# A change to a kernel

A Trainium2 kernel in raw Bass. Each change is traced through the code before it is run; then its result is given, and at the end why.

## The inputs

From the reference program:

~~~python
D_MODEL = 1024
BATCH = 1
SEQ = 256
DEPTH = 2
SGU_CHUNK = 128
SGU_GROUPS = 4
SGU_WIDTH = 512
SGU_GROUP_W = SGU_WIDTH // SGU_GROUPS
SSM_WIDTH = 512
SSM_GROUP = 16
SSM_GROUPS = SSM_WIDTH // SSM_GROUP
SSM_STATE = 64
DT_MIN = 0.001
DT_MAX = 0.1
ATT_HEADS = 8
HEAD_DIM = 64
ATT_WIDTH = ATT_HEADS * HEAD_DIM
MOBA_BLOCK = 256
MOBA_TOPK = 3
Q_CHUNK = 128
N_BRANCH = 3
IN_COLS = 2 * SGU_WIDTH + SSM_WIDTH + 3 * ATT_WIDTH + N_BRANCH * D_MODEL
D_FF = -(-8 * D_MODEL // (3 * 256)) * 256
DN_ALPHA = (2 * DEPTH) ** 0.25
DN_BETA = (8 * DEPTH) ** -0.25
LN_EPS = 1e-5
NEG_INF = -1e30
DEPTH_2 = 1
CTX_LEN = 256
GRID_W = 64
H_M = 8
D_HM = 64
W_M = H_M * D_HM
H_R = 8
D_HR = 64
W_R = H_R * D_HR
MIX_W = W_M + W_R
W_LORA = 64
A_LORA = 64
G_LORA = 128
CONV_K = 3
CONV_CH = 2 * W_M + 3 * W_R
SECTION_WIDTHS = (W_M, W_M, W_R, W_R, W_R, W_M, W_M, 4 * H_M, W_LORA, W_LORA, A_LORA, G_LORA)
IN_COLS_2 = sum(SECTION_WIDTHS)
CHUNK = 64
N_GROUPS = 4
E_PER_GROUP = 8
def setup_inputs(seed=0):
    out = dict(first_inputs(seed))
    for name, value in second_inputs(seed + 1).items():
        if name != "x":
            out[name + "_2"] = value
    return out
def setup_inputs(seed=0):
    import zlib
    import numpy as np
    out = dict(_drawn_inputs(seed))
    spreads = {}
    factors = {'sgu_ln_g': 5.478,
     'sgu_ln_b': 7.02,
     'sgu_b': 4.491,
     'ssm_lambda_re': 64.0,
     'ssm_lambda_im': 28.896,
     'ssm_log_dt': 27.24,
     'ssm_b_re': 37.44,
     'ssm_b_im': 35.856,
     'ssm_c_re': 23.56,
     'ssm_c_im': 30.296,
     'glu_b': 25.149,
     'm_bias_i_2': 3.523,
     'm_norm_w_2': 3.095,
     'r_kk_2': 35.754,
     'r_ka_2': 3.331,
     'r_norm_w_2': 3.056,
     'r_norm_b_2': 14.485,
     'ln2_b_2': 2.823,
     'rt_g_b_2': 4.578,
     'rt_e_b_2': 12.711}
    for name, (base, spread) in spreads.items():
        noise = np.random.default_rng([zlib.crc32(name.encode()), seed]).standard_normal(out[name].shape)
        drawn = base * np.exp(spread * noise) if base else spread * noise
        out[name] = jnp.asarray(drawn.astype(out[name].dtype))
    for name, factor in factors.items():
        out[name] = (out[name] * factor).astype(out[name].dtype)
    return out
~~~

## The kernel

This version passes the check below. Parts that the changes do not touch are left out, as marked.

~~~python
import math
from contextlib import ExitStack
import numpy as np
import concourse.bass as bass
from concourse import mybir
ALU = mybir.AluOpType
ACT = mybir.ActivationFunctionType
AX_X = mybir.AxisListType.X
F32 = mybir.dt.float32
P = 128
D = 1024
DC = D // P
# ... lines 13 to 15 left out
BANK = 512
BANKS = 8
# ... lines 18 to 31 left out
SLOT = 4096
# ... lines 33 to 36 left out
DMAS = {"w13": 2, "pair_in": 2}
PAIR_SLOTS = 4
# ... lines 39 to 46 left out
    keys = [("xT", q) for q in range(4)] + [("vec", 0), ("wT", 0), ("CT", 0), ("CT", 1)]
# ... lines 48 to 83 left out
class Tickets:
    def __init__(self, phases, pick, n, counted=lambda ph, key: 1):
        self.at, base = {}, [0] * n
        for ph in phases:
# ... lines 88 to 98 left out
            base = [x + ph.times * y for x, y in zip(base, per)]
    def value(self, key, it, ago=0):
# ... lines 101 to 103 left out
class Chain:
    def __init__(self, sem, base=0, it=0, per=0):
        self.sem, self.base, self.it, self.per, self.n = sem, base, it, per, 0
    def count(self):
        self.n += 1
        return self.it * self.per + (self.base + self.n)
    def end(self, times=1):
        assert times == 1 or self.per == self.n, f"a run of the body has {self.n} steps"
        return self.base + times * self.n
class Kit:
    def __init__(self, nc, ctx, phases, events):
        self.closes = {g: u for ph in phases for g, u in ph.closes.items()}
        self.banks = Tickets(phases, lambda ph: ph.groups, BANKS)
        self.fills = Tickets(phases, lambda ph: ph.groups, BANKS, lambda ph, key: key not in ph.closes)
        ring = [ph for ph in phases if ph.name != "pairs"]
        pairs = [ph for ph in phases if ph.name == "pairs"]
        self.ring = Tickets(ring, lambda ph: ph.units, SLOTS)
        self.landings = Tickets(ring, lambda ph: ph.units, SLOTS, lambda ph, key: DMAS.get(key[0], 1))
        own = Tickets(pairs, lambda ph: ph.units, PAIR_SLOTS)
        self.ring.at |= {key: (SLOTS + b, first, per) for key, (b, first, per) in own.at.items()}
        own = Tickets(pairs, lambda ph: ph.units, PAIR_SLOTS, lambda ph, key: DMAS.get(key[0], 1))
        self.landings.at |= {key: (SLOTS + b, first, per) for key, (b, first, per) in own.at.items()}
        sem = lambda name: ctx.enter_context(nc.semaphore(name))
        self.bank_filled = [sem(f"bank{b}_filled") for b in range(BANKS)]
        self.bank_drained = [sem(f"bank{b}_drained") for b in range(BANKS)]
        self.slot_landed = [sem(f"slot{s}_landed") for s in range(SLOTS + PAIR_SLOTS)]
        self.slot_used = [sem(f"slot{s}_used") for s in range(SLOTS + PAIR_SLOTS)]
        self.sync_steps, self.tensor_steps = sem("sync_steps"), sem("tensor_steps")
        self.per = dict(events)
        self.sem = {name: sem(name) for name in events}
        self.psum = ctx.enter_context(nc.psum_tensor("psum", [P, BANKS, BANK], F32))
# ... lines 135 to 140 stand in the diff
        if key in self.closes:
            return self.ring.value(self.closes[key], it, ago)[1] + 1
        return self.fills.value(key, it, ago)[1]
    def empty(self, key):
        return self.bank_drained[self.banks.at[key][0]]
    def empty_count(self, key, it=0):
        return self.banks.value(key, it)[1]
    def drained_count(self, key, it=0, ago=0):
        return self.banks.value(key, it, ago)[1] + 1
    def used_up(self, key):
        return self.slot_used[self.ring.at[key][0]]
    def free_count(self, key, it=0):
# ... lines 153 to 155 left out
    def landed_count(self, key, it=0):
# ... lines 157 to 162 left out
    def count(self, name, it=0, n=None):
        unit = 16 if name.startswith("dma_") else 1
        n = self.per[name] if n is None else n
        return it * (self.per[name] * unit) + n * unit
# ... lines 167 to 172 left out
def layer_sync(sp, K, A):
    with sp.Fori(0, DEPTH) as l:
        one = bass.ds(l, 1)
        def par(dst, src, name="dma_params"):
# ... lines 177 to 184 left out
        for nat, src in ((K.b_nat_re, A["ssm_b_re"]), (K.b_nat_im, A["ssm_b_im"])):
# ... lines 186 to 188 left out
        for nat, src in ((K.c_nat_re, A["ssm_c_re"]), (K.c_nat_im, A["ssm_c_im"])):
# ... lines 190 to 199 left out
        src = {"glu_w": A["glu_w"], "w_a": A["w_branch_a"], "w_b": A["w_branch_b"], "w_c": A["w_branch_c"]}
        for kind, c in filter(None, layer_units()):
# ... lines 202 to 211 left out
            elif kind == "w_out":
                if c == 0:
                    sp.wait_ge(K.empty(("y", 3)), K.drained_count(("y", 3), l))
                    sp.sem_inc(K.sync_steps, 1)
                    for i, vec in enumerate((A["ln1_g"], A["ln1_b"], A["ln2_g"], A["ln2_b"])):
                        sp.dma_start(K.ln_rows[:, i, :], vec[one, :].broadcast_to([P, D])).then_inc(K.sem["dma_ln"], 16)
# ... lines 218 to 232 left out
def layer_tensor(pe, K):
# ... lines 234 to 236 left out
    pairs = cols(T)
    with pe.Fori(0, DEPTH) as l:
# ... lines 239 to 277 left out
        bank = K.bank(("vec", 0))
# ... lines 279 to 282 left out
        bank = K.bank(("wT", 0))
# ... lines 284 to 298 left out
        for i, nat in enumerate((K.bbar_re, K.bbar_im)):
            pe.wait_ge(K.empty(("BT", i)), K.empty_count(("BT", i), l))
# ... lines 301 to 303 left out
            ins.then_inc(K.full(("BT", i)), 1)
        project("q", 3)
        def state_inputs(n):
            b, j0 = n // 2, 2 * (n % 2)
            if n == 0:
                for i in range(2):
                    pe.wait_ge(K.empty(("BT", i)), K.drained_count(("BT", i), l))
# ... lines 311 to 434 left out
        banks = {(tt, hf): K.bank(("f2", tt, hf)) for tt in range(TT) for hf in range(2)}
# ... lines 436 to 450 left out
def layer_scalar(act, K):
    with act.Fori(0, DEPTH) as l:
        def drain(key, dst, fn=ACT.Copy, src=lambda bank: bank, **kw):
            act.wait_ge(K.full(key), K.full_count(key, l))
            act.activation(dst, src(K.bank(key)), fn, **kw).then_inc(K.empty(key), 1)
        pairs = lambda bank: bank.rearrange("p (k n) -> p k n", k=2)
        for q in range(4):
            drain(("xT", q), K.xT[:, 2 * q:2 * q + 2, :], src=pairs)
# ... lines 459 to 464 left out
        for i in range(2):
            drain(("ssm", i), K.zssm[:, 2 * i:2 * i + 2, :], src=pairs)
# ... lines 467 to 472 left out
        for i in range(2):
            drain(("u", i), K.uT[:, 2 * i:2 * i + 2, :], ACT.Gelu_apprx_tanh, src=pairs)
        for i, dst in enumerate((K.bT_re, K.bT_im)):
            act.wait_ge(K.full(("BT", i)), K.full_count(("BT", i), l))
# ... lines 477 to 479 left out
            ins.then_inc(K.empty(("BT", i)), 1)
        act.wait_ge(K.sem["v_var"], K.count("v_var", l))
        act.activation(K.v_std, K.v_mv[:, :, 1], ACT.Sqrt).then_inc(K.sem["v_std"], 1)
        for i in range(2):
            drain(("q", i), K.qT[:, 2 * i:2 * i + 2, :], src=pairs)
# ... lines 485 to 492 left out
        K.link_act = Chain(K.act_done, 0, l, ACT_LINKS)
        rotation(0)
        rotation(1)
        for i in range(2):
            drain(("k", i), K.kT[:, 2 * i:2 * i + 2, :], src=pairs)
        for tt in range(TT):
            drain(("av", tt), K.av[:, tt, :])
        for n in range(HEADS):
# ... lines 501 to 508 left out
            for g in GATES_WITH[n]:
                drain(("gate", g), K.gates[:, 2 * g:2 * g + 2, :], ACT.Sigmoid, src=pairs)
# ... lines 511 to 529 left out
        for q in range(4):
            drain(("x1T", q), K.xT[:, 2 * q:2 * q + 2, :], src=pairs)
# ... lines 532 to 538 left out
def layer_gpsimd(pool, K):
    with pool.Fori(0, DEPTH) as l:
        link = Chain(K.pool_done, 0, l, POOL_LINKS)
# ... lines 542 to 546 left out
        def angles(n):
# ... lines 548 to 550 left out
            pool.tensor_tensor(out, K.token.unsqueeze(1).broadcast_to([P, 2, T]),
                                    K.sv[:, 3, 2 * n:2 * n + 2].unsqueeze(2).broadcast_to([P, 2, T]), ALU.mult).then_inc(link.sem, 1)
# ... lines 553 to 590 left out
def layer_vector(dve, K):
    with dve.Fori(0, DEPTH) as l:
        link = Chain(K.dve_done, 0, l, 0)
        link.per = K.dve_links
        V, sv = K.vec, K.sv
        tt_op, ts_op = dve.tensor_tensor, dve.tensor_scalar
        dve.wait_ge(K.sem["dma_params"], K.count("dma_params", l))
        dve.tensor_copy(K.vrows[64:64 + ST, :].rearrange("t (g p) -> t g p", g=2),
                                 K.dtrow[64:64 + ST, :].unsqueeze(2).broadcast_to([ST, 2, 64])).then_inc(K.sem["dt_row"], 1)
# ... lines 600 to 663 left out
        def stats(src, mv, st, n):
            for i in range(n):
                dve.bn_stats(st[:, i, :], src[:, i * BANK:(i + 1) * BANK]).then_inc(link.sem, 1)
# ... lines 667 to 669 left out
            dve.bn_aggr(mv, st[:, 0:n, :].rearrange("p a b -> p (a b)")).then_inc(link.sem, 1)
# ... lines 671 to 744 left out
        pairs = lambda bank: bank.rearrange("p (k n) -> p k n", k=2)
# ... lines 746 to 764 left out
        def norm(name, key, row, last):
# ... lines 766 to 775 left out
            for tt in range(TT):
# ... lines 777 to 787 left out
                elif tt == TT - 1:
                    ins.then_inc(K.sem[last], 1)
# ... lines 790 to 793 left out
        for c in range(FFN_UNITS):
            dve.wait_ge(K.empty(("f1", c)), K.drained_count(("f1", c), l))
            dve.wait_ge(K.full(("f3", c)), K.full_count(("f3", c), l))
            tt_op(K.hT[:, 2 * c:2 * c + 2, :], pairs(K.silu[:, c % 2, :]), pairs(K.bank(("f3", c))), ALU.mult).then_inc(K.empty(("f3", c)), 1)
        norm("x2", "f2", 2, "x_in")
        link.end(DEPTH)
S_ALL = 2 * T
SB = S_ALL // P
HH = 8
ZS = 2
Z0 = 32
CH = 64
HP = HH // 2
# ... lines 807 to 821 left out
    keys = [("bvec", 0)]
# ... lines 823 to 842 left out
CHUNKS = S_ALL // CH
LAT = T // CH
def wkv_groups():
    keys = []
    for c in range(CHUNKS + 1):
# ... lines 848 to 852 left out
        for z in range(ZS):
            if c < CHUNKS:
                keys += [("t1", c, z), ("t2", c, z)]
            if c > LAT:
                keys += [("y", c - 1, z)]
            if 0 < c < CHUNKS:
                keys += [("st", c - 1, z)]
        if c == CHUNKS:
            break
        for n in range(1, LEVELS + 1):
            for z in range(ZS):
                if n < LEVELS:
                    keys += [("pw", n, c, z)]
                if n > 1:
                    keys += [("iv", n, c, z)]
# ... lines 868 to 874 stand in the diff
    keys = [(k, hp) for k in ("ym", "yv") for hp in range(HP)] + [("g1", i) for i in range(2)]
    keys += [("out2", tt, hf) for hf in range(2) for tt in range(TT)] + [("h2T", q) for q in range(4)]
    keys += [("rt", tt) for tt in range(TT)] + [("h2", tt, hf) for tt in range(TT) for hf in range(2)]
    return keys + [("g2", i) for i in range(2)] + [("pos", tt) for tt in range(TT)]
def tail_closes():
# ... lines 880 to 890 left out
    keys = [("in", 0), ("xg", 0), ("xg", 1), ("hidT", 0), ("in", 1), ("down", 0), ("hidT", 1), ("putT", 0), ("down", 1)]
# ... lines 892 to 951 left out
def mid_tensor(pe, K):
    ident = K.ident
    def product(out, pairs_, last=None):
        for i, (a, b) in enumerate(pairs_):
            ins = pe.matmul(out, a, b, start=i == 0, stop=i == len(pairs_) - 1)
        if last:
            ins.then_inc(K.full(last), 1)
# ... lines 959 to 962 left out
    bank = K.bank(("bvec", 0))
# ... lines 964 to 1004 left out
    bank = K.bank(("lw", 0))
    product(bank, [(w[:, kc, 32:160], K.hsT[:, kc, :]) for kc in range(DC)], ("lw", 0))
    pe.wait_ge(K.empty(("la", 0)), K.empty_count(("la", 0)))
    bank = K.bank(("la", 0))
    product(bank[0:64, :], [(w[:, kc, 160:224], K.hsT[:, kc, :]) for kc in range(DC)], ("la", 0))
    pe.wait_ge(K.empty(("lg", 0)), K.empty_count(("lg", 0)))
    bank = K.bank(("lg", 0))
# ... lines 1012 to 1034 left out
        bank = K.bank(("al", c))
# ... lines 1036 to 1045 left out
        bank = K.bank(("gl", i))
# ... lines 1047 to 1055 left out
        bank = K.bank(("ss", c))
# ... lines 1057 to 1062 left out
        bank = K.bank(("mv", i))
# ... lines 1064 to 1068 left out
        bank = K.bank(("bs", i))
# ... lines 1070 to 1072 left out
    bank = K.bank(("gT", 0))
    n = Z0 + HH
    for i in range(SB):
        ins = pe.transpose(bank[:, i * n:(i + 1) * n], K.g_row[0:n, i * P:(i + 1) * P], ident[0:n, 0:n])
# ... lines 1077 to 1084 left out
        bank = K.bank(("bG", h))
# ... lines 1086 to 1099 left out
        bank = K.bank(("em", hp))
# ... lines 1101 to 1125 left out
        bank = K.bank((mean, hp))
# ... lines 1127 to 1130 left out
        bank = K.bank((var, hp))
# ... lines 1132 to 1137 left out
def mid_scalar(act, K):
    link = Chain(K.act_done, K.act_base)
    def drain(key, dst, fn=ACT.Copy, n=BANK, parts=slice(None), src=lambda b: b, **kw):
# ... lines 1141 to 1169 left out
        ins = act.activation(K.row_t[r, :], K.row_t[r, :], ACT.Ln, bias=1.0)
# ... lines 1171 to 1174 left out
    def centre(name, i, base, dst, n):
        act.wait_ge(K.full((name, i)), K.full_count((name, i)))
        bank = K.bank((name, i))
        if n == 1:
            act.activation(dst[:, i, :], bank, ACT.Copy, scale=K.taps[:, 4, base + i:base + i + 1]).then_inc(K.sem[name + "_center"], 1)
            return
        for j in range(2):
            c = 2 * i + j
            act.activation(dst[:, c, :], bank[:, j * T:(j + 1) * T], ACT.Copy,
                                    scale=K.taps[:, 4, base + c:base + c + 1]).then_inc(K.sem[name + "_center"], 1)
# ... lines 1185 to 1216 left out
    for h in range(HH):
        for z in range(ZS):
            n = 2 * h + z
            act.wait_ge(K.sem["expo_in"], K.count("expo_in", 0, n + 1))
            act.activation(K.st[:, h % 2, z, :, :], K.st[:, h % 2, z, :, :], ACT.Exp).then_inc(K.sem["expo"], 1)
# ... lines 1222 to 1237 left out
def mid_gpsimd(pool, K):
    link = Chain(K.pool_done, K.pool_base)
# ... lines 1240 to 1255 left out
        at = 0 if z == 0 else CH - 1
# ... lines 1257 to 1260 left out
    for z in range(ZS):
        pool.tensor_copy(K.pick[:, z], K.ident[:, Z0 * z:Z0 * z + HH].unsqueeze(2).broadcast_to([P, HH, P])).then_inc(link.sem, 1)
        pool.wait_ge(link.sem, link.count())
    pool.sem_inc(K.sem["pick"], 1)
    for h in range(HH):
        for z in range(ZS):
            n = 2 * h + z
            pool.wait_ge(K.sem["expo"], K.count("expo", 0, n + 1))
            st = K.st[:, h % 2, z, SB // 2:, :]
# ... lines 1270 to 1272 left out
    K.pool_base = link.base + link.n
def mid_vector(dve, K):
    link = Chain(K.dve_done, K.dve_base)
    tt_op, ts_op, stt = dve.tensor_tensor, dve.tensor_scalar, dve.scalar_tensor_tensor
# ... lines 1277 to 1285 left out
    bank = K.bank(("bvec", 0))
# ... lines 1287 to 1305 left out
        bank = K.bank(("mod", m))
# ... lines 1307 to 1313 left out
        ins = dve.tensor_copy(K.gate_w[:, :, Z0 * k:Z0 * k + HH], w[:, :, lo:lo + HH])
    ins.then_inc(K.sem["gate_w"], 1)
    dve.wait_ge(K.full(("lif", 0)), K.full_count(("lif", 0)))
    bank = K.bank(("lif", 0))
# ... lines 1318 to 1320 left out
        ins = ts_op(K.lf_row[r, :], bank[f, :], K.bias_f[f, :], None, ALU.add)
# ... lines 1322 to 1345 left out
        ins = tt_op(K.neg_m[r, :], K.neg_G[r, :], b[r, T:], ALU.subtract)
# ... lines 1347 to 1351 left out
    def conv(name, key, dst, c, base, lat_only):
        dve.wait_ge(K.full(key), K.full_count(key))
        bank = K.bank(key)
# ... lines 1355 to 1358 left out
        last = None
        for dy, dx in conv_taps():
            w = K.taps[:, 3 * (dy + 1) + dx + 1, base + c:base + c + 1]
            for ctx in ((False,) if lat_only or dy else (False, True)):
                if last is not None:
                    last.then_inc(link.sem, 1)
# ... lines 1365 to 1371 left out
                last = stt(out=o, in0=i, scalar=w, in1=o, op0=ALU.mult, op1=ALU.add)
# ... lines 1373 to 1396 left out
    for c in range(4):
        last = conv("rr", ("rr", c // 2), K.r_T, c, 8, True)
        if c % 2 == 0:
            last.then_inc(link.sem, 1)
            dve.wait_ge(link.sem, link.count())
        else:
            last.then_inc(K.empty(("rr", c // 2)), 1)
# ... lines 1404 to 1410 left out
    for c in range(4):
        last = conv("mk", ("mk", c), K.km, c, 4, False)
        last.then_inc(K.empty(("mk", c)), 1)
# ... lines 1414 to 1427 left out
    for c in range(4):
        last = conv("mq", ("mq", c // 2), K.qm, c, 0, True)
        if c % 2 == 0:
            last.then_inc(link.sem, 1)
            dve.wait_ge(link.sem, link.count())
        else:
            last.then_inc(K.empty(("mq", c // 2)), 1)
# ... lines 1435 to 1438 left out
        bank = K.bank(("bs", i)).rearrange("p (k n) -> p k n", k=2)
# ... lines 1440 to 1446 left out
        bank = K.bank(("bG", h))
# ... lines 1448 to 1490 left out
        ins = tt_op(K.mixed[:, hp, :], K.mixed[:, hp, :], K.mixed_gate[:, hp, :], ALU.mult)
# ... lines 1492 to 1496 left out
    K.dve_base = link.base + link.n
def head_norm_vector(dve, K, link, mean, var, centred, v, std, src, eps):
# ... lines 1499 to 1510 left out
    for hp in range(HP - 2, HP):
# ... lines 1512 to 1517 left out
    dve.wait_ge(link.sem, link.count())
def chunk_at(c, z):
    first = (c // LAT) * T
    return first + (c % LAT) * CH if z == 0 else first + T - CH - (c % LAT) * CH
def turn_of(c, z):
# ... lines 1523 to 1540 stand in the diff
            pe.wait_ge(K.empty(key), K.drained_count(key))
    def inner(c, z):
        t, lat = K.wkv[z], c >= LAT
        pe.wait_ge(K.sem["hats"], turn_of(c, z))
        kr = t.decayed(c, lat)
        each(("mr", c, z), 2 if lat else 1, (t.b, kr))
        each(("m", c, z), 1, (t.decayed(c, False)[:, :, 0, :], t.b))
        each(("nr", c, z), 2 if lat else 1, (t.k, kr))
    def turned(c, z):
# ... lines 1550 to 1564 stand in the diff
        z_now, zt_now = now[:, :, 0, :], now[:, :, 1, :]
        if n == 1:
            drained(("mr", c, z), ("m", c, z))
        else:
            drained(("pw", n - 1, c, z))
# ... lines 1570 to 1589 stand in the diff
        each(("nv", c, z), 1, (t.nk[:, :, 0, :], t.own(c, VT)))
    def solved(c, z):
        t = K.wkv[z]
        drained(("iv", LEVELS, c, z), ("nv", c, z))
        each(("wu", c, z), 2, (t.inv, t.own(c, KRT, 2)))
    def moved(c, z):
        t = K.wkv[z]
        drained(("wu", c, z), ("t1", c, z))
        if c == CHUNKS - 1:
            each(("gr", c, z), 1, (t.wu[:, :, 0, :], t.own(c, RB)))
        elif c >= LAT:
            each(("gr", c, z), 2, (t.wu[:, :, 0, :], t.own(c, RB, 2)))
        else:
            each(("gr", c, z), 1, (t.wu[:, :, 0, :], t.own(c, BT)))
    def outputs(c, z):
        t = K.wkv[z]
        u0, vt = t.wu[:, :, 1, :], t.own(c, VT)
        if c > 0:
            drained(("gr", c, z), ("st", c - 1, z))
# ... lines 1609 to 1620 stand in the diff
                inner(c, z)
            if c > 1:
                moved(c - 1, z)
        for z in range(ZS):
            if c < CHUNKS:
                turned(c, z)
            if c > 0:
                outputs(c - 1, z)
        if c == CHUNKS:
# ... lines 1630 to 1638 left out
def wkv_scalar(act, K):
    def decay(c, z):
        t = K.wkv[z]
        if c > 0:
            act.wait_ge(K.full(("t2", c - 1, z)), K.full_count(("t2", c - 1, z)))
        if c > 1:
            act.wait_ge(K.empty(("st", c - 2, z)), K.drained_count(("st", c - 2, z)))
        at = chunk_at(c, z)
        cum = K.cum[:, z, :, at:at + CH]
        one = 1 if z == 0 else 0
        act.activation(t.p[:, c % 2, :, one:one + CH], cum, ACT.Exp, scale=-DECAY_SCALE)
        act.activation(t.p_inv, cum, ACT.Exp, scale=DECAY_SCALE).then_inc(K.sem["decay"], 1)
    def copy(key, dst, src):
        act.wait_ge(K.full(key), K.full_count(key))
        act.activation(dst, src, ACT.Copy).then_inc(K.empty(key), 1)
    act.wait_ge(K.sem["wkv_tiles"], K.count("wkv_tiles"))
    for z in range(ZS):
        decay(0, z)
# ... lines 1657 to 1681 stand in the diff
        p = t.p[:, c % 2]
        before, upto = (p[:, :, 0:CH], p[:, :, 1:CH + 1]) if z == 0 else (p[:, :, 1:CH + 1], p[:, :, 0:CH])
        kr = t.decayed(c, True)
        tt_op(kr[:, :, 0, :], K.kh[:, :, at:at + CH], before, ALU.mult)
        if c >= LAT:
            tt_op(kr[:, :, 1, :], K.r_T[:, :, at - T:at - T + CH], upto, ALU.mult)
        tt_op(t.kb, K.k_and_a[:, :, :, at:at + CH], t.p_inv.unsqueeze(1).broadcast_to([P, 2, HP, CH]), ALU.mult).then_inc(K.sem["hats"], 1)
    def inner(c, z):
        t, lat = K.wkv[z], c >= LAT
# ... lines 1691 to 1700 stand in the diff
        t, lat = K.wkv[z], c >= LAT
# ... lines 1702 to 1708 stand in the diff
        if c == CHUNKS - 1:
            out, add, n = t.gr[:, :, 0:1, :], t.r_and_one(c)[:, :, 0:1, :], 1
        elif c >= LAT:
# ... lines 1712 to 1735 stand in the diff
            dve.wait_ge(K.sem["inv_start"], turn_of(c, z))
# ... lines 1737 to 1743 stand in the diff
        for z in range(ZS):
            if c < CHUNKS:
                inner(c, z)
            if c > 1:
                moved(c - 1, z)
        if c < CHUNKS:
            for z in range(ZS):
                pairs(c, z)
        if c > 0:
            for z in range(ZS):
                outputs(c - 1, z)
        if c == CHUNKS:
            break
        for n in range(2, LEVELS + 1):
            for z in range(ZS):
# ... lines 1759 to 1764 stand in the diff
    pool.wait_ge(link.sem, link.count())
    pool.affine_select(out=K.earlier, in_=K.earlier, compare_op=ALU.is_gt, fill=0.0, base=0, pattern=[[1, P]],
                       channel_multiplier=-1).then_inc(link.sem, 1)
    pool.wait_ge(link.sem, link.count())
    pool.memset(K.masks.rearrange("p z n t -> p (z n t)"), 1.0).then_inc(link.sem, 1)
    pool.wait_ge(link.sem, link.count())
    pool.memset(K.one, 0.0).then_inc(link.sem, 1)
    pool.wait_ge(link.sem, link.count())
    for r in HEAD_ROWS:
        for z in range(ZS):
            sign = 1 if z == 0 else -1
            for n, compare in enumerate((ALU.is_gt, ALU.is_ge)):
                m = K.masks[r, z, n, :]
                pool.affine_select(out=m, in_=m, compare_op=compare, fill=0.0, base=0, pattern=[[sign, CH]],
# ... lines 1779 to 1783 left out
    pool.iota(K.rank, pattern=[[-1, EXPERTS]], base=EXPERTS, channel_multiplier=0, allow_small_or_imprecise_dtypes=True).then_inc(link.sem, 1)
    pool.wait_ge(link.sem, link.count())
    pool.wait_ge(K.sem["h_m_done"], K.count("h_m_done"))
    for t in K.wkv:
        pool.tensor_copy(t.kr[:, :, 4, :], K.one.unsqueeze(1).broadcast_to([P, HP, CH])).then_inc(link.sem, 1)
# ... lines 1789 to 1791 left out
    K.pool_base = link.base + link.n
# ... lines 1793 to 1807 left out
        src = A["w_ada_2"] if kind == "ada" else A["w_out_2"]
# ... lines 1809 to 1811 left out
def tail_tensor(pe, K):
# ... lines 1813 to 1836 left out
        bank = K.bank(("h2T", q)).rearrange("p (k n) -> p k n", k=2)
# ... lines 1838 to 1845 left out
    for tt in range(TT):
        pe.wait_ge(K.empty(("rt", tt)), K.empty_count(("rt", tt)))
        bank = K.bank(("rt", tt))
# ... lines 1849 to 1851 left out
        pe.matmul(out, K.ones[0:1, :], K.rt_bias[0:1, :], start=False, stop=True).then_inc(K.full(("rt", tt)), 1)
# ... lines 1853 to 1866 left out
        ins = pe.matmul(out, K.earlier, K.chosen[:, tt, :], start=tt == 0, stop=True)
# ... lines 1868 to 1872 left out
def tail_scalar(act, K):
# ... lines 1874 to 1882 left out
        bank = K.bank(("h2T", q))
# ... lines 1884 to 1892 left out
    for tt in range(TT):
        for hf in range(2):
# ... lines 1895 to 1897 left out
            act.activation(half, bank, ACT.Copy).then_inc(K.empty(("h2", tt, hf)), 1)
# ... lines 1899 to 1908 left out
        ins = dve.tensor_tensor(x, x, K.ln2_rows[:, row + 1, :], ALU.add)
# ... lines 1910 to 1921 left out
def tail_vector(dve, K):
    link = Chain(K.dve_done, K.dve_base)
    tt_op, ts_op, stt = dve.tensor_tensor, dve.tensor_scalar, dve.scalar_tensor_tensor
    col = lambda name, i=0, n=1: K.vec2[:, VROWS[name][0] + i:VROWS[name][0] + i + n]
    for z in range(ZS):
        dve.wait_ge(K.empty(("y", CHUNKS - 1, z)), K.drained_count(("y", CHUNKS - 1, z)))
    dve.sem_inc(K.sem["y_ready"], 4)
    dve.tensor_copy(K.c_rows, K.c_col[:, :, 0:1].broadcast_to([P, DC, P])).then_inc(K.sem["c_rows"], 1)
# ... lines 1930 to 1971 left out
    K.dve_base = link.base + link.n
def route(dve, K, link, tt):
    tt_op, ts_op, stt = dve.tensor_tensor, dve.tensor_scalar, dve.scalar_tensor_tensor
    dve.wait_ge(K.full(("rt", tt)), K.full_count(("rt", tt)))
    bank = K.bank(("rt", tt))
# ... lines 1977 to 1999 left out
    tt_op(eight(le), eight(le), t[:, G:2 * G].unsqueeze(2).broadcast_to([P, G, PER_GROUP]), ALU.add).then_inc(link.sem, 1)
# ... lines 2001 to 2020 left out
def plan(dve, K, link):
    tt_op, ts_op, stt = dve.tensor_tensor, dve.tensor_scalar, dve.scalar_tensor_tensor
# ... lines 2023 to 2031 left out
    dve.tensor_tensor_scan(ends, K.ones[:, 0:EXPERTS], blocks, 0.0, ALU.mult, ALU.add).then_inc(link.sem, 1)
# ... lines 2033 to 2047 left out
    for tt in range(TT):
# ... lines 2049 to 2051 left out
        for k in range(TOP):
            tt_op(t, K.chosen[:, tt, :], K.rt_hot[:, tt, 1 + k, :], ALU.mult).then_inc(link.sem, 1)
            dve.wait_ge(link.sem, link.count())
            dve.tensor_reduce(K.place[:, tt, k:k + 1], t, AX_X, ALU.add).then_inc(link.sem, 1)
# ... lines 2056 to 2143 left out
def pair_scalar(act, K):
    blocks = block_count(act, K)
    for q in range(2):
        act.wait_ge(K.full(("first", q)), K.full_count(("first", q)))
        act.activation(K.xg[:, 4 * q:4 * q + 4, :], by_pair(K.bank(("first", q))), ACT.Copy).then_inc(K.empty(("first", q)), 1)
    with act.Fori(0, PAIRS) as i, act.If(i * 2 < blocks):
# ... lines 2150 to 2153 left out
        def hidden_turned(j):
            act.wait_ge(K.full(("hidT", j)), K.full_count(("hidT", j), i))
            bank = K.bank(("hidT", j))[:, 0:EC * PLACES].rearrange("p (k n) -> p k n", k=EC)
            act.activation(K.p_hidT[:, j], bank, ACT.Copy).then_inc(K.empty(("hidT", j)), 1)
        def out_low(j):
            act.wait_ge(K.full(("down", j)), K.full_count(("down", j), i))
            act.activation(K.p_out[j * PLACES:(j + 1) * PLACES, 0, :], K.bank(("down", j))[0:PLACES, :], ACT.Copy).then_inc(
# ... lines 2161 to 2164 left out
        for q in range(2):
            act.wait_ge(K.full(("xg", q)), K.full_count(("xg", q), i))
            act.activation(K.xg[:, 4 * q:4 * q + 4, :], by_pair(K.bank(("xg", q))), ACT.Copy).then_inc(K.empty(("xg", q)), 1)
# ... lines 2168 to 2170 left out
        act.activation(K.put_T.rearrange("p a b -> p (a b)"), K.bank(("putT", 0))[:, 0:T], ACT.Copy).then_inc(K.empty(("putT", 0)), 1)
# ... lines 2172 to 2175 left out
        ins = dve.tensor_scalar(K.hit[:, tt, 0, :], slots, K.place[:, tt, 0:1], None, ALU.is_equal)
# ... lines 2177 to 2179 left out
        ins = dve.scalar_tensor_tensor(out=K.chosen_at[:, tt, :], in0=slots, scalar=K.place[:, tt, 1:2], in1=K.hit[:, tt, 0, :],
                                       op0=ALU.is_equal, op1=ALU.add)
# ... lines 2182 to 2191 left out
        ins = dve.tensor_tensor(K.weight_at[:, tt, :], K.hit[:, tt, 1, :], K.hit[:, tt, 2, :], ALU.add)
    ins.then_inc(K.sem["weighted"], 1)
PLACE_LINKS, FIRST_LINKS = 4, 2
def pair_vector(dve, K):
    blocks = block_count(dve, K)
    link = Chain(K.place_done)
# ... lines 2198 to 2202 left out
    with dve.Fori(0, PAIRS) as i, dve.If(i * 2 < blocks):
        link = Chain(K.place_done, FIRST_LINKS, i, PLACE_LINKS)
# ... lines 2205 to 2222 left out
        dve.tensor_scalar(K.place, K.place, 2.0 * PLACES, None, ALU.subtract).then_inc(link.sem, 1)
# ... lines 2224 to 2235 left out
    link = Chain(K.dve_done, K.dve_base)
# ... lines 2237 to 2257 left out
        self.sbuf, self.size, self.at, self.top = sbuf, size, 0, 0
# ... lines 2259 to 2270 left out
    K.x_tok, K.xT = tile(TT, D), tile(DC, T)
    K.uT, K.v_ln, K.zssm, K.y_g, K.oT, K.av = (tile(WC, T) for _ in range(6))
    K.v_ln = K.v_ln.rearrange("p a b -> p (a b)").rearrange("p (a b) -> p a b", a=TT)
    K.av = K.av.rearrange("p a b -> p (a b)").rearrange("p (a b) -> p a b", a=TT)
    at = tile.at
    K.qT, K.kT = tile(WC, T), tile(WC, T)
    tile.at = at
    K.merged = tile(DC, T)
    at = tile.at
    K.hT = tile(FC, T)
    tile.at = at
    K.gates = tile(3 * DC, T)
    K.bT_re, K.bT_im = tile(4, BANK), tile(4, BANK)
    K.cT_re, K.cT_im = tile(WC, P), tile(WC, P)
    K.b_nat_re, K.b_nat_im = tile(ST, 32), tile(ST, 32)
    K.c_nat_re, K.c_nat_im = tile(WC, P), tile(WC, P)
    K.w_nat, K.wT = tile(WC, P), tile(WC, P)
    K.vrows, K.vec, K.dtrow, K.sgu_bias = tile(P), tile(P), tile(2), tile(W5)
    K.v_gain, K.v_bias = (K.oT.rearrange("p a b -> p (a b)")[:, i * W5:(i + 1) * W5] for i in range(2))
    K.sv, K.decay = tile(11, ST), tile(ST)
    K.v_mv, K.v_std, K.x_mv, K.x_std, K.bn = tile(TT, 2), tile(TT), tile(TT, 2), tile(TT), tile(2, 6)
    K.score, K.prob, K.probT = tile(2, 3 * P), tile(2, 3 * P), tile(2, 3 * P)
# ... lines 2293 to 2303 left out
class Wkv:
# ... lines 2305 to 2314 left out
    def powers(self, n):
        return self.x[:, :, 2 * (n % 2):2 * (n % 2) + 2, :]
    def own(self, c, i, n=1):
        at = 5 + 6 * (c % 2) + i
        return self.x[:, :, at, :] if n == 1 else self.x[:, :, at:at + n, :]
    def strict_out(self, c, lat):
        return self.x[:, :, 0:6 + 6 * (c % 2):5 + 6 * (c % 2), :] if lat else self.x[:, :, 0:1, :]
    def pairs_out(self, c, lat):
        return self.nk[:, :, 0:2 + c % 2:1 + c % 2, :] if lat else self.nk[:, :, 0:1, :]
# ... lines 2324 to 2328 left out
RB, BT, KT, VT, KRT, NV = range(6)
# ... lines 2330 to 2333 left out
def second_tiles(K, tile):
# ... lines 2335 to 2393 left out
    own = [tile(SLOT) for _ in range(2)]
# ... lines 2395 to 2400 left out
def constants(pool, K):
# ... lines 2402 to 2407 left out
    pool.iota(K.token, pattern=[[1, T]], base=0, channel_multiplier=0, allow_small_or_imprecise_dtypes=True).then_inc(link.sem, 1)
    pool.wait_ge(link.sem, link.count())
    for lo, n, base in ((0, P, 0), (P, T, -P)):
        part = K.distance[:, lo:lo + n]
        pool.iota(part, pattern=[[1, n]], base=base, channel_multiplier=-1, allow_small_or_imprecise_dtypes=True).then_inc(link.sem, 1)
# ... lines 2413 to 2426 left out
def program(nc, A, out):
# ... lines 2428 to 2433 left out
    with ExitStack() as ctx:
        sem = lambda name: ctx.enter_context(nc.semaphore(name))
        K = Kit(nc, ctx, phases, LAYER_EVENTS | MID_EVENTS | CHUNK_EVENTS | TAIL_EVENTS | PAIR_EVENTS)
        K.setup_done, K.dve_done, K.act_done, K.pool_done = map(sem, ("setup_done", "dve_done", "act_done", "pool_done"))
# ... lines 2438 to 2509 left out
~~~

## The check

Each version is built for the chip and then run in the instruction-level simulator with its race detector on. The run must end, and the outputs must be finite and agree with the reference within bounds. A version can fail by a data race, a semaphore race, a deadlock, NaN or inf, wrong values, a read of memory that it has not written, or a refusal by the build. The simulator fills memory that was never written with NaN and refuses most reads of bytes that still belong to an earlier tile.

## Change 1, to the kernel above

~~~diff
--- before.py
+++ after.py
@@ -135,6 +135,10 @@
         self.slot = ctx.enter_context(nc.sbuf_tensor("ring", [P, SLOTS, SLOT], F32))
     def bank(self, key):
         return self.psum[:, self.banks.at[key][0], :]
+    def two_banks(self, key):
+        b = self.banks.at[key][0]
+        assert b % 2 == 0
+        return self.psum[:, b:b + 2, :]
     def full(self, key):
         return self.used_up(self.closes[key]) if key in self.closes else self.bank_filled[self.banks.at[key][0]]
     def full_count(self, key, it=0, ago=0):
@@ -868,7 +872,7 @@
             if n == 1:
                 keys += [("nv", c, z) for z in range(ZS)]
         keys += [("wu", c, z) for z in range(ZS)]
-    return keys
+    return [key for key in keys for key in (key, None)]
 def tail_units():
     return [("ada", 4), ("ada", 5), ("wo2", 0), ("wo2", 1), ("ada", 10), ("ada", 11)]
 def tail_groups():
@@ -1523,18 +1527,45 @@
     return c * ZS + z + 1
 def by_pair(bank, n=P):
     return bank[:, 0:HP * n].rearrange("p (u n) -> p u n", u=HP)
-def by_two(bank, n=2):
-    return bank[:, 0:HP * n * CH].rearrange("p (u n t) -> p u n t", u=HP, n=n)
+def by_head(banks, n=CH):
+    return banks.rearrange("p b (u n) -> p (b u) n", u=2)[:, :, 0:n]
+def by_two(banks, n=2):
+    return by_head(banks, n * CH).rearrange("p u (n t) -> p u n t", n=n)
+def apart(banks):
+    return banks.rearrange("p b (u n) -> p b u n", u=2)[:, :, :, 2 * CH:3 * CH]
 HEAD_ROWS = [slice(h * HD, (h + 1) * HD) for h in range(2)]
+CROSSED = HP // 2
+def quadrants(us=range(CROSSED)):
+    for u in us:
+        for h in range(2):
+            yield u, HEAD_ROWS[h], HEAD_ROWS[1 - h]
+        for h in range(2):
+            yield u + CROSSED, HEAD_ROWS[h], HEAD_ROWS[h]
+def halves(us=range(HP)):
+    return [(u, r, r) for u in us for r in HEAD_ROWS]
 def wkv_tensor(pe, K):
     one = K.one
+    ones = one.unsqueeze(1).broadcast_to([P, HP, CH])
     def each(key, n, *terms):
         pe.wait_ge(K.empty(key), K.empty_count(key))
-        bank = by_pair(K.bank(key), n * CH)
-        for u in range(HP):
+        bank = by_head(K.two_banks(key), n * CH)
+        for two in range(CROSSED):
             for i, (a, b) in enumerate(terms):
-                for r in HEAD_ROWS:
-                    ins = pe.matmul(bank[r, u, :], a[r, u], b[r, u], start=i == 0, stop=i == len(terms) - 1)
+                for u, r, out in quadrants([two]):
+                    ins = pe.matmul(bank[out, u, :], a[r, u], b[r, u], start=i == 0, stop=i == len(terms) - 1)
+        ins.then_inc(K.full(key), 1)
+    def with_state(key, terms, a, b):
+        pe.wait_ge(K.empty(key), K.empty_count(key))
+        banks = K.two_banks(key)
+        bank, side = by_head(banks, CH), apart(banks)
+        for two in range(CROSSED):
+            for i, (x, y) in enumerate(terms):
+                for u, r, out in quadrants([two]):
+                    place = side[out, 0, u, :] if u < CROSSED else bank[out, u, :]
+                    pe.matmul(place, x[r, u], y[r, u], start=i == 0, stop=u < CROSSED and i == len(terms) - 1)
+            for u, r, out in halves([two + CROSSED, two]):
+                place = side[out, 1, u, :] if u < CROSSED else bank[out, u, :]
+                ins = pe.matmul(place, a[r, u], b[r, u], start=u < CROSSED, stop=True)
         ins.then_inc(K.full(key), 1)
     def drained(*keys):
         for key in keys:
@@ -1550,15 +1581,22 @@
         t = K.wkv[z]
         at = chunk_at(c, z)
         v, kr = K.rv[:, :, at:at + CH], t.decayed(c, False)[:, :, 0, :]
-        for name, two in (("t1", (t.b, t.k)), ("t2", (v, kr))):
-            key = (name, c, z)
-            pe.wait_ge(K.empty(key), K.empty_count(key))
-            bank = by_two(K.bank(key))
-            for i, src in enumerate(two):
-                for u in range(HP):
-                    for r in HEAD_ROWS:
-                        ins = pe.matmul(bank[r, u, i, :], src[r, u, :], one[r, :], start=True, stop=True)
-            ins.then_inc(K.full(key), 1)
+        key = ("t1", c, z)
+        pe.wait_ge(K.empty(key), K.empty_count(key))
+        bank = by_two(K.two_banks(key))
+        for i, src in enumerate((t.b, t.k)):
+            for u, r, out in quadrants():
+                ins = pe.matmul(bank[out, u, i, :], src[r, u, :], one[r, :], start=True, stop=True)
+        ins.then_inc(K.full(key), 1)
+        key = ("t2", c, z)
+        pe.wait_ge(K.empty(key), K.empty_count(key))
+        banks = K.two_banks(key)
+        bank, side = by_two(banks), apart(banks)
+        for u, r, out in quadrants():
+            pe.matmul(side[out, 0, u, :] if u < CROSSED else bank[out, u, 0, :], v[r, u, :], one[r, :], start=True, stop=True)
+        for u, r, out in halves():
+            ins = pe.matmul(side[out, 1, u, :] if u < CROSSED else bank[out, u, 1, :], kr[r, u, :], one[r, :], start=True, stop=True)
+        ins.then_inc(K.full(key), 1)
     def level(n, c, z):
         t = K.wkv[z]
         now = t.powers(n - 1)
@@ -1570,20 +1608,19 @@
         if n < LEVELS:
             key = ("pw", n, c, z)
             pe.wait_ge(K.empty(key), K.empty_count(key))
-            bank = by_two(K.bank(key))
+            bank = by_two(K.two_banks(key))
             for i, (a, b) in enumerate(((zt_now, z_now), (z_now, zt_now))):
                 if i == 0 and n == LEVELS - 1:
                     continue
-                for u in range(HP):
-                    for r in HEAD_ROWS:
-                        ins = pe.matmul(bank[r, u, i, :], a[r, u], b[r, u], start=True, stop=True)
+                for u, r, out in quadrants() if n > 1 else halves():
+                    ins = pe.matmul(bank[out, u, i, :], a[r, u], b[r, u], start=True, stop=True)
             ins.then_inc(K.full(key), 1)
         if n == 2:
             pe.wait_ge(K.sem["inv_start"], turn_of(c, z))
         elif n > 2:
             drained(("iv", n - 1, c, z))
         if n > 1:
-            each(("iv", n, c, z), 1, (zt_now, t.inv))
+            each(("iv", n, c, z), 1, (zt_now, t.inv), (ones, t.inv))
     def values(c, z):
         drained(("nr", c, z), ("t2", c, z))
         t = K.wkv[z]
@@ -1609,12 +1646,13 @@
         else:
             drained(("wu", c, z), ("t1", c, z))
         if c >= LAT:
-            each(("y", c, z), 1, (u0, t.own(c, RB)), (vt, t.nk[:, :, 1 + c % 2, :]), (t.s, t.gr[:, :, 0, :]))
+            with_state(("y", c, z), [(u0, t.own(c, RB)), (vt, t.nk[:, :, 1 + c % 2, :])], t.s, t.gr[:, :, 0, :])
         if c < CHUNKS - 1:
             terms = [(t.own(c, KT), vt), (t.own(c, BT), u0)]
             if c > 0:
-                terms += [(t.gr[:, :, 1, :], t.s)]
-            each(("st", c, z), 1, *terms)
+                with_state(("st", c, z), terms, t.gr[:, :, 1, :], t.s)
+            else:
+                each(("st", c, z), 1, *terms)
     for c in range(CHUNKS + 1):
         for z in range(ZS):
             if c < CHUNKS:
@@ -1657,25 +1695,30 @@
     for c in range(CHUNKS):
         for z in range(ZS):
             t = K.wkv[z]
-            copy(("t1", c, z), t.own(c, BT, 2), by_two(K.bank(("t1", c, z))))
-            copy(("t2", c, z), t.own(c, VT, 2), by_two(K.bank(("t2", c, z))))
+            copy(("t1", c, z), t.own(c, BT, 2), by_two(K.two_banks(("t1", c, z))))
+            key = ("t2", c, z)
+            act.wait_ge(K.full(key), K.full_count(key))
+            act.activation(t.own(c, VT, 2)[:, CROSSED:], by_two(K.two_banks(key))[:, CROSSED:], ACT.Copy)
+            act.activation(t.own(c, VT, 2)[:, 0:CROSSED], apart(K.two_banks(key)).rearrange("p n u t -> p u n t"),
+                           ACT.Copy).then_inc(K.empty(key), 1)
         for n in range(1, LEVELS):
             for z in range(ZS):
                 t, key = K.wkv[z], ("pw", n, c, z)
                 last = slice(1 if n == LEVELS - 1 else 0, 2)
-                copy(key, t.powers(n)[:, :, last, :], by_two(K.bank(key))[:, :, last, :])
+                copy(key, t.powers(n)[:, :, last, :], by_two(K.two_banks(key))[:, :, last, :])
             if n == 1:
                 for z in range(ZS):
                     key = ("nv", c, z)
-                    copy(key, K.wkv[z].own(c, NV), by_pair(K.bank(key), CH))
+                    copy(key, K.wkv[z].own(c, NV), by_head(K.two_banks(key), CH))
             if n in (2, 3) and c < CHUNKS - 1:
                 decay(c + 1, n - 2)
         for z in range(ZS):
             key = ("wu", c, z)
-            copy(key, K.wkv[z].wu, by_two(K.bank(key)))
+            copy(key, K.wkv[z].wu, by_two(K.two_banks(key)))
 def wkv_vector(dve, K):
     tt_op, stt = dve.tensor_tensor, dve.scalar_tensor_tensor
     spread = lambda a: a.unsqueeze(1).broadcast_to([P, HP, *a.shape[1:]])
+    link = Chain(K.dve_done, K.dve_base)
     def hats(c, z):
         t, at = K.wkv[z], chunk_at(c, z)
         dve.wait_ge(K.sem["decay"], turn_of(c, z))
@@ -1691,10 +1734,10 @@
         n = 2 if lat else 1
         key = ("mr", c, z)
         dve.wait_ge(K.full(key), K.full_count(key))
-        tt_op(t.strict_out(c, lat), by_two(K.bank(key), n), spread(K.masks[:, z, 0:n, :]), ALU.mult).then_inc(K.empty(key), 1)
+        tt_op(t.strict_out(c, lat), by_two(K.two_banks(key), n), spread(K.masks[:, z, 0:n, :]), ALU.mult).then_inc(K.empty(key), 1)
         key = ("m", c, z)
         dve.wait_ge(K.full(key), K.full_count(key))
-        tt_op(t.powers(0)[:, :, 1, :], by_pair(K.bank(key), CH), spread(K.masks[:, 1 - z, 0, :]), ALU.mult).then_inc(K.empty(key), 1)
+        tt_op(t.powers(0)[:, :, 1, :], by_head(K.two_banks(key), CH), spread(K.masks[:, 1 - z, 0, :]), ALU.mult).then_inc(K.empty(key), 1)
         dve.wait_ge(K.empty(("mr", c, z)), K.drained_count(("mr", c, z)))
         tt_op(t.inv, t.powers(0)[:, :, 0, :], spread(K.one), ALU.add).then_inc(K.sem["inv_start"], 1)
     def pairs(c, z):
@@ -1702,7 +1745,7 @@
         n = 2 if lat else 1
         key = ("nr", c, z)
         dve.wait_ge(K.full(key), K.full_count(key))
-        tt_op(t.pairs_out(c, lat), by_two(K.bank(key), n), spread(K.masks[:, z, 0:n, :]), ALU.mult).then_inc(K.empty(key), 1)
+        tt_op(t.pairs_out(c, lat), by_two(K.two_banks(key), n), spread(K.masks[:, z, 0:n, :]), ALU.mult).then_inc(K.empty(key), 1)
     def moved(c, z):
         t, key = K.wkv[z], ("gr", c, z)
         dve.wait_ge(K.full(key), K.full_count(key))
@@ -1712,24 +1755,41 @@
             out, add, n = t.gr, t.r_and_one(c), 2
         else:
             out, add, n = t.gr[:, :, 1:2, :], t.kr[:, :, 4:5, :], 1
-        tt_op(out, by_two(K.bank(key), n), add, ALU.add).then_inc(K.empty(key), 1)
+        tt_op(out, by_two(K.two_banks(key), n), add, ALU.add).then_inc(K.empty(key), 1)
     def outputs(c, z):
         t = K.wkv[z]
         if c >= LAT:
             key, at = ("y", c, z), chunk_at(c, z) - T
             dve.wait_ge(K.full(key), K.full_count(key))
-            y = K.y_sum[:, :, at:at + CH]
+            straight, (moved_part, kept_part) = by_head(K.two_banks(key), CH), (apart(K.two_banks(key))[:, n] for n in range(2))
+            y, x = K.y_sum[:, CROSSED:, at:at + CH], K.y_sum[:, 0:CROSSED, at:at + CH]
             if c < LAT + LAT // 2:
-                dve.tensor_copy(y, by_pair(K.bank(key), CH)).then_inc(K.empty(key), 1)
+                dve.tensor_copy(x, moved_part).then_inc(link.sem, 1)
+                dve.tensor_copy(y, straight[:, CROSSED:])
             else:
                 before = ("y", 2 * LAT - 1 - (c - LAT), 1 - z)
                 dve.wait_ge(K.empty(before), K.drained_count(before))
-                tt_op(y, y, by_pair(K.bank(key), CH), ALU.add).then_inc(K.empty(key), 1)
+                tt_op(x, x, moved_part, ALU.add).then_inc(link.sem, 1)
+                tt_op(y, y, straight[:, CROSSED:], ALU.add)
+            dve.wait_ge(link.sem, link.count())
+            tt_op(x, x, kept_part, ALU.add).then_inc(K.empty(key), 1)
         if c < CHUNKS - 1:
             key = ("st", c, z)
             last = t.p[:, c % 2, :, CH:CH + 1] if z == 0 else t.p[:, c % 2, :, 0:1]
+            last = last.broadcast_to([P, HP, CH])
             dve.wait_ge(K.full(key), K.full_count(key))
-            tt_op(t.s, by_pair(K.bank(key), CH), last.broadcast_to([P, HP, CH]), ALU.mult).then_inc(K.empty(key), 1)
+            straight = by_head(K.two_banks(key), CH)
+            if c == 0:
+                tt_op(t.s, straight, last, ALU.mult).then_inc(K.empty(key), 1)
+                return
+            moved_part, kept_part = (apart(K.two_banks(key))[:, n] for n in range(2))
+            s = t.s[:, 0:CROSSED]
+            dve.tensor_copy(s, moved_part).then_inc(link.sem, 1)
+            tt_op(t.s[:, CROSSED:], straight[:, CROSSED:], last[:, CROSSED:], ALU.mult)
+            dve.wait_ge(link.sem, link.count())
+            tt_op(s, s, kept_part, ALU.add).then_inc(link.sem, 1)
+            dve.wait_ge(link.sem, link.count())
+            tt_op(s, s, last[:, 0:CROSSED], ALU.mult).then_inc(K.empty(key), 1)
     def grow(n, c, z):
         t, key = K.wkv[z], ("iv", n, c, z)
         if n == 2:
@@ -1737,7 +1797,7 @@
         else:
             dve.wait_ge(K.empty(("iv", n - 1, c, z)), K.drained_count(("iv", n - 1, c, z)))
         dve.wait_ge(K.full(key), K.full_count(key))
-        tt_op(t.inv, t.inv, by_pair(K.bank(key), CH), ALU.add).then_inc(K.empty(key), 1)
+        dve.tensor_copy(t.inv, by_head(K.two_banks(key), CH)).then_inc(K.empty(key), 1)
     for z in range(ZS):
         hats(0, z)
     for c in range(CHUNKS + 1):
@@ -1759,6 +1819,7 @@
                 grow(n, c, z)
             if n in (3, 4) and c < CHUNKS - 1:
                 hats(c + 1, n - 3)
+    K.dve_base = link.base + link.n
 def wkv_tiles_gpsimd(pool, K):
     link = Chain(K.pool_done, K.pool_base)
     pool.memset(K.earlier, 1.0).then_inc(link.sem, 1)
~~~

### Trace

1. The hunks in the diff's order.
 - `two_banks` gives a view of banks b and b+1 and asserts that b is even.
 - `wkv_groups` puts a `None` after every key.
 - New views: `by_head` (256-column slots), `by_two`, and `apart` (columns 128:192 of each slot).
 - New loops: `quadrants`, in which heads 0 and 1 change partition halves, and `halves`. `each` is rewritten and `with_state` is new.
 - `turned` splits t1 and t2. `level` adds the term `(ones, t.inv)`.
 - `outputs` on PE uses `with_state`.
 - ACT copies t2 in two parts.
 - DVE uses the new views, a `link` chain on `K.dve_done`, split y and st drains, and a copy in `grow`.

2. Views. `two_banks` is [128, 2, 512] and `by_head` makes four slots of 256, so slots 0 and 1 lie in bank b and slots 2 and 3 in bank b+1. `by_two` covers columns 0:128 of a slot and `apart` covers 128:192. No columns are shared, and no output crosses a bank.

3. Do the exchanged halves agree? The question concerns heads 0 and 1, with S for straight and X for exchanged.
 - mr, m, nr, BT, KT and V come out X. `kr` goes through `halves`, so KRT stays S.
 - Level 1 uses `halves`, so power 1 stays X. From n = 2 both the powers and `t.inv` flip at each level, and their operands match: X with X at n = 2, S with S at n = 3.
 - nv (X with X) gives S, beside KRT in S. wu then needs `t.inv` in S, which holds for an even LEVELS. The value is left out, but a 64-row inverse by squaring takes 6.
 - wu is X. gr from wu with RB or BT is S, and it is added to the S tile `r_and_one`.
 - y and st: the moved terms come back to S, and the state term (S with S) goes through `halves` into `side[out, 1, u, :]`. DVE adds the two parts.
 The parity agrees throughout.

4. Written bits. The Trainium skill's PSUM page says that a starting matmul clears the bits of the whole bank in the quadrants written. In `with_state` with two = 0, u = 2 opens in bank b+1 and its state term is added with `start=u < CROSSED`, which is False. Only after that does u = 0 start at `side[out, 1, 0, :]` in the same bank. No open sum loses its bits. `each` also closes all terms of one `two` before the next starts.

5. Row tiles. Exchanged products go to bank b and straight ones to bank b+1, so a bank half receives one row tile in each key. Level 1 puts only straight products into both banks. The two row tiles of a bank meet in disjoint partition halves.

6. Is `None` understood by `Tickets`? Lines 88 to 98 are left out. `filter(None, layer_units())` shows that unit lists hold `None`, and the same class takes them. For `assert b % 2 == 0` to hold, a `None` must use up a bank. Keys therefore go to bank pairs (0,1), (2,3), (4,5), (6,7) in turn: four places where eight stood before.

7. Bank b+1 at the phase edges. PE's first group waits for `K.sem["hats"]`, which follows the `decay` of ACT and the earlier DVE queue, so the previous phase's reads are over. After the phase, the wait on the last y drains leads to `y_ready`. How the tail's PE waits on it is left out.

8. Four places instead of eight: can PE and DVE still follow each other? PE's order in one c is `inner(c, z)`, then `moved(c - 1, z)` if c > 1, for each z. `inner` issues mr, m, nr, and `moved` issues gr. Key lines 848 to 852 are left out. These names must be listed there, ahead of t1 and t2, and the five lines fit three inner keys and one gr per z.
 - At c = 0 and c = 1 there is no gr. The six groups are mr0, m0, nr0, mr1, m1, nr1 in places k to k+5. nr1 falls on m0's place, which DVE `inner` has drained. This goes through, and `pairs` drains nr before any later group is needed.

9. c = 2, counting from k: mr(2,0) k, m(2,0) k+1, nr(2,0) k+2, gr(1,0) k+3, mr(2,1) k+4, m(2,1) k+5, nr(2,1) k+6, gr(1,1) k+7. With four places, nr(2,1) has the same pair as nr(2,0), four groups earlier.
 - PE reaches nr(2,1) in `each`: `pe.wait_ge(K.empty(key), K.empty_count(key))`. It needs the drain of nr(2,0).
 - That drain is in DVE's `pairs`: `tt_op(t.pairs_out(c, lat), by_two(K.two_banks(key), n), ...).then_inc(K.empty(key), 1)`.

10. DVE's order at c = 2:
 - `inner(2, 0)` drains mr and m.
 - `moved(1, 0)` drains gr(1,0).
 - `inner(2, 1)` drains mr and m, which PE could place on k and k+1.
 - `moved(1, 1)` begins with `dve.wait_ge(K.full(key), K.full_count(key))` for gr(1,1).
 - Only afterwards comes `for z in range(ZS): pairs(c, z)`.
 PE issues gr(1,1) after nr(2,1), in program order. So PE waits for `pairs(2, 0)`, DVE waits for gr(1,1), and neither can move.

11. Can something break the cycle? ACT drains only t1, t2, pw, nv and wu, so nr has no other drainer. The count for nr(2,1) includes nr(2,0) on the same bank semaphore. With eight single banks, nr(2,0) at k+2 and nr(2,1) at k+6 had different banks, and gr(1,1) at k+7 fitted too. The halved ring is what closes the cycle, and it depends on no timing.

12. Remaining places.
 - The t2 parts on ACT: the second carries the increment, and ACT is strict FIFO. The shapes [P, 2, 2, 64] agree.
 - In `outputs`, the second add on `x` waits for `link.count()`, and each DVE instruction has at most one PSUM tensor.
 - `grow` copies a complete product that includes the identity term, and `ones` comes from `K.one`, which earlier products already use.

13. Weighing. Arithmetic, bits and operands hold. The cycle at c = 2 is met on every schedule, given one gr after three inner groups for each z. The uncertainty is in the unseen key lines and the unseen `Tickets` body. The forecast is a hang between PE at nr(2,1) and DVE at gr(1,1).

Verdict before the run: it deadlocks (chance of passing: 9 in 100).

### Result

The version deadlocked.

~~~text
DeadlockException: Deadlock detected!
simulate(): machine quiescent with 60 timeline(s) still parked — deadlock:
  core 0 I-11825: parked on SemWait { wait: SyncWait { sync_type: semaphore, id: 102, ant_name: Some("bank2_filled"), wait_mode: sem_ge_imm, wait_value: Some(59), wait_reg: None }, receive_overhead_ns: 7 }
  core 0 I-12756: parked on SemWait { wait: SyncWait { sync_type: semaphore, id: 96, ant_name: Some("barrier_Pool_Activation_PE_DVE_SP_gather"), wait_mode: sem_ge_imm, wait_value: Some(4), wait_reg: None }, receive_overhead_ns: 8 }
  core 0 I-1854: parked on SemWait { wait: SyncWait { sync_type: semaphore, id: 104, ant_name: Some("bank4_filled"), wait_mode: sem_ge_imm, wait_value: Some(57), wait_reg: None }, receive_overhead_ns: 8 }
[cut]
~~~

## Trying a fix

Steps 9 to 11 found this. If the phase starts at bank 0 and LEVELS is 6, gr(1,1) is likely the group awaited by `bank2_filled` 59, and t1(2,0), queued behind it, by `bank4_filled` 57. PE's own wait is likely in the cut part.

~~~diff
--- before.py
+++ after.py
@@ -1805,9 +1805,7 @@
             if c < CHUNKS:
                 inner(c, z)
+                pairs(c, z)
             if c > 1:
                 moved(c - 1, z)
-        if c < CHUNKS:
-            for z in range(ZS):
-                pairs(c, z)
         if c > 0:
             for z in range(ZS):
~~~

DVE now drains mr, m and nr before gr, in PE's order, so nr(2,1) gets its pair. The later printed groups also find the group four places back drained. Writing `t.nk` earlier looks safe: DVE has already waited for products issued after nv(c-1), and for y(c-2). The left-out PE level loop and the tail's first use of odd banks, whose semaphores the new groups never count, remain as risks. Chance of passing: 80 in 100.

The patched version passed the check.

The pass confirms that draining nr before the wait for gr removes the deadlock, and that the earlier writes of `t.nk` raise no race in the simulator (not run on a chip). The patch cures the fault and keeps the whole change. It gives up some freedom: `moved(c - 1, z)` now stands behind the wait for nr of the same `z`, and `inner(c, 1)` behind that for nr(c,0). The likely readings of the message rested on left-out lines. The left-out level loop and the tail showed no error.

## Why change 1 failed

Rule, from the code: PE fills and DVE drains in program order, so the drain of a place must not stand behind a wait for a group that PE fills only after it has reused that place. Before the change, eight single banks kept nr(2,0) and nr(2,1) on different banks. By the code's semaphore waits a chip would hang as well (not run).

The trace in hindsight. The forecast was right, by the real cause: steps 8 to 11, with step 10 deciding it through `pairs` standing after `moved(1, 1)`. One wording is false, without bearing on the verdict: steps 1 and 3 speak of heads 0 and 1, but `u` counts pairs of heads (`HP = HH // 2`, two `HEAD_ROWS` for each `u`), so `quadrants` exchanges the halves of pairs 0 and 1, four heads. Steps 6 and 8 rested on left-out lines, the body of `Tickets` and the keys for mr, m, nr and gr; step 3 assumed an even LEVELS. The pass of the patched version bears these out for the simulator: the exchanged halves, `None` using up a bank, and the phase edges raise no error there.

To carry over. When a change halves the places of a bank ring, walk the new ring through each trip whose set of groups differs from the one before (here c = 2, the first with gr and still without y), and check that each reused place is drained before its drainer waits on a group filled after that reuse.
